# A change to a kernel

A Trainium2 kernel in Tile for eight cores. Each change is traced through the code before it is run; then its result is given, and at the end why.

## The inputs

From the reference program:

~~~python
D_MODEL = 1024
BATCH = 1
SEQ = 1024
DEPTH = 2
N_META = 16
N_MIXERS = 2
RMS_EPS = 1e-6
MLA_HEADS = 8
QK_NOPE = 128
QK_ROPE = 64
V_HEAD = 128
Q_LORA = 384
KV_LORA = 256
MLA_WIDTH = MLA_HEADS * V_HEAD
ROPE_BASE = 10000.0
Q_BLOCK = 128
MASK_VALUE = -1e30
LRU_WIDTH = 1024
LRU_BLOCKS = 4
LRU_BLOCK = LRU_WIDTH // LRU_BLOCKS
CONV_WIDTH = 4
LRU_C = 8.0
kernel_name = 'mla_rglru_interleaved_hybrid'
_drawn_inputs = setup_float32
def setup_float32(seed: int = 0) -> dict:
    key = jax.random.key(0)
    ks = jax.random.split(key, 24)
    n_a = (DEPTH + 1) // 2
    n_b = DEPTH // 2
    d = D_MODEL
    f32 = jnp.float32
    def nrm(k, shape, fan_in):
        return jax.random.normal(k, shape, f32) * (fan_in ** -0.5)
    def gain(k, shape):
        return 1.0 + 0.01 * jax.random.normal(k, shape, f32)
    a_in_cols = Q_LORA + KV_LORA + QK_ROPE + MLA_WIDTH
    u0 = jax.random.uniform(ks[17], (n_b, LRU_WIDTH), f32, minval=0.9, maxval=0.999)
    s0 = u0 ** (1.0 / LRU_C)
    lam = jnp.log(s0) - jnp.log1p(-s0)
    return {
        'x': jax.random.normal(ks[0], (BATCH, SEQ, d), f32),
        'meta_tokens': jax.random.normal(ks[1], (N_META, d), f32),
        'a_norm_g': gain(ks[2], (n_a, d)),
        'a_w_in': nrm(ks[3], (n_a, d, a_in_cols), d),
        'a_q_norm_g': gain(ks[4], (n_a, Q_LORA)),
        'a_kv_norm_g': gain(ks[5], (n_a, KV_LORA)),
        'a_w_uq': nrm(ks[6], (n_a, Q_LORA, MLA_HEADS * (QK_NOPE + QK_ROPE)), Q_LORA),
        'a_w_ukv': nrm(ks[7], (n_a, KV_LORA, MLA_HEADS * (QK_NOPE + V_HEAD)), KV_LORA),
        'a_w_out': nrm(ks[8], (n_a, MLA_WIDTH, d), MLA_WIDTH),
        'b_norm_g': gain(ks[9], (n_b, d)),
        'b_w_in': nrm(ks[10], (n_b, d, 2 * LRU_WIDTH), d),
        'b_conv_w': nrm(ks[11], (n_b, CONV_WIDTH, LRU_WIDTH), CONV_WIDTH),
        'b_conv_b': 0.01 * jax.random.normal(ks[12], (n_b, LRU_WIDTH), f32),
        'b_w_rg': nrm(ks[13], (n_b, LRU_BLOCKS, LRU_BLOCK, LRU_BLOCK), LRU_BLOCK),
        'b_b_rg': 0.01 * jax.random.normal(ks[14], (n_b, LRU_WIDTH), f32),
        'b_w_ig': nrm(ks[15], (n_b, LRU_BLOCKS, LRU_BLOCK, LRU_BLOCK), LRU_BLOCK),
        'b_b_ig': 0.01 * jax.random.normal(ks[16], (n_b, LRU_WIDTH), f32),
        'b_lam': lam,
        'b_w_out': nrm(ks[18], (n_b, LRU_WIDTH, d), LRU_WIDTH),
        'final_norm_g': gain(ks[19], (d,)),
    }
def setup_float32(seed=0):
    import zlib
    import numpy as np
    out = dict(_drawn_inputs(seed))
    spreads = {}
    factors = {'a_norm_g': 8.0,
     'a_q_norm_g': 8.0,
     'a_kv_norm_g': 8.0,
     'b_norm_g': 40.448,
     'b_b_rg': 64.0,
     'b_b_ig': 64.0,
     'final_norm_g': 181.113,
     'b_conv_b': 41.364}
    for name, (base, spread) in spreads.items():
        noise = np.random.default_rng([zlib.crc32(name.encode()), seed]).standard_normal(out[name].shape)
        drawn = base * np.exp(spread * noise) if base else spread * noise
        out[name] = __import__('jax').numpy.asarray(drawn.astype(out[name].dtype))
    for name, factor in factors.items():
        out[name] = (out[name] * factor).astype(out[name].dtype)
    return out
def setup_inputs():
    return {k: jnp.asarray(v).astype(jnp.bfloat16) for k, v in setup_float32(0).items()}
~~~

## The kernel

This version passes the check below.

~~~python
from contextlib import ExitStack
import numpy as np
from concourse import mybir, bass
from concourse.libnrt import PhysicalAddress, get_dma_mask_from_physical, logical_to_physical_core_id
BF = mybir.dt.bfloat16
F16 = mybir.dt.float16
F32 = mybir.dt.float32
ALU = mybir.AluOpType
AF = mybir.ActivationFunctionType
AX = mybir.AxisListType
G = [list(range(8))]
ALLAX = ("core_a", "core_b", "hbm")
W = 144
EPS = 1e-6
SC = 192.0 ** -0.5
def input_shard_spec():
    return {
        "a_w_uq": (None, None, ALLAX),
        "a_w_ukv": (None, None, ALLAX),
    }
def _rope_rows(pos):
    inv = 10000.0 ** (-np.arange(0, 64, 2, dtype=np.float64) / 64)
    ang = np.outer(inv, pos.astype(np.float64))
    c, s = np.cos(ang), np.sin(ang)
    cos = np.concatenate([c, c], 0)
    sin = np.concatenate([-s, s], 0)
    return cos, sin
def _consts():
    pc = np.zeros((8, 128, 330), np.float16)
    for r in range(8):
        cos, sin = _rope_rows(np.arange(128 * r, 128 * r + W))
        pc[r, :, 0:W] = np.concatenate([cos, cos], 0)
        pc[r, :, W:2 * W] = np.concatenate([sin, sin], 0)
        m = (np.arange(8) < r).astype(np.float32)
        ma = m.copy(); ma[0] = 0
        mb = 1 - m; mb[0] = 0
        pc[r, 0:16, 288:304] = np.eye(16) * float(r != 0)
        pc[r, 32:48, 288:304] = np.eye(16) * float(r == 0)
        pc[r, :, 304:312] = ma
        pc[r, :, 312:320] = mb
        pc[r, :, 320:328] = m
        pc[r, :, 328] = float(r == 0)
    cos, sin = _rope_rows(np.arange(1040))
    qt = np.concatenate([cos, sin], 0).astype(np.float16)
    ca = np.zeros((128, 400), np.float32)
    ca[:, 0:128] = np.eye(128)
    q, k = np.meshgrid(np.arange(128), np.arange(128), indexing="ij")
    ca[:, 128:256] = np.where(k <= q, 0, -1e30)
    ca[:, 256:384] = 1.0
    q, k = np.meshgrid(np.arange(128), np.arange(16), indexing="ij")
    ca[:, 384:400] = np.where((q < 112) | (k <= q - 112), 0, -1e30)
    return pc, qt, ca
def kernel(tc, ins, outs):
    nc = tc.nc
    out = outs[0]
    pcn, qtn, can = _consts()
    import ml_dtypes
    pc_d = nc.inline_tensor(pcn, "pc_tab")
    qt_d = nc.inline_tensor(qtn, "qt_tab")
    ca_d = nc.inline_tensor(can.astype(ml_dtypes.bfloat16), "ca_tab")
    V, S, P, T, D = nc.vector, nc.scalar, nc.gpsimd, nc.tensor, nc.sync
    with tc.sbuf_pool(name="sb", bufs=1) as sb, tc.sbuf_pool(name="wk", bufs=2) as wk, \
            tc.psum_pool(name="ps", bufs=1) as ps:
        def st(shape, dt, name):
            return sb.tile(shape, dt, name=name)
        paS = ExitStack()
        pa = paS.enter_context(tc.sbuf_pool(name="pa", bufs=1))
        def sA(shape, dt, name):
            return pa.tile(shape, dt, name=name)
        def sB(shape, dt, name):
            return pb_.tile(shape, dt, name=name)
        def psS():
            return ps.tile([128, 1024], F32, name="pS", tag="pS", bufs=3)
        def psX():
            return ps.tile([128, 512], F32, name="pX", tag="pX", bufs=1)
        def psT():
            return ps.tile([128, 1024], F16, name="pT", tag="pT", bufs=1)
        rot = [0]
        def psG():
            rot[0] += 1
            return psS() if rot[0] % 4 else psX()
        def behind(load, trig):
            tc.add_manual_dep(load.ins, trig.ins.name, SYNC, reason="bulk load behind the exchange")
        onr = st([128, W], F16, "onr")
        P.memset(onr[:], 1.0)
        wz = st([128, 512], BF, "wz")
        V.memset(wz[:], 0.0)
        def warm(n):
            pw = psX()
            for _ in range(n):
                T.matmul(pw[:], lhsT=wz[:, 0:128], rhs=wz[:], start=True, stop=True)
        warm(18)
        class Act:
            users, cur = [], None
            def __getattr__(self, n):
                return getattr(nc.scalar, n)
            def activation(self, out, in_, func, **k):
                r = nc.scalar.activation(out, in_, func, **k)
                if func in (AF.Ln, AF.Exp, AF.Tanh, AF.Sqrt):
                    tc.add_manual_dep(r.ins, Act.cur.ins.name, NOSYNC, reason="act table")
                    Act.users.append(r)
                return r
            def table(self, name):
                r = nc.scalar.preload_act_table_set(name)
                for u in Act.users:
                    tc.add_manual_dep(r.ins, u.ins.name, NOSYNC, reason="act table")
                Act.users, Act.cur = [], r
        S = Act()
        SYNC = mybir.DependencyInfo(mybir.DependencyClass.Sync, mybir.DependencyReason.DATA)
        NOSYNC = mybir.DependencyInfo(mybir.DependencyClass.NoSync, mybir.DependencyReason.DATA)
        epc = st([128, 8], F32, "epc")
        for i_, v_ in enumerate((1024 * EPS, 384 * EPS, 256 * EPS, float(np.log(32.0)), EPS)):
            V.memset(epc[:, i_:i_ + 1], v_)
        def rsqrt(dst, src, e, b=None):
            S.activation(dst, src, AF.Ln, bias=epc[:, e:e + 1])
            if b is None:
                S.activation(dst, dst, AF.Exp, scale=-0.5)
            else:
                S.activation(dst, dst, AF.Exp, scale=-0.5, bias=epc[:, b:b + 1])
        pid = nc.sync.partition_id()
        xs = st([128, 1024], BF, "xs")
        xh = st([128, 1024], BF, "xh")
        V.memset(xh[:], 0.0)
        wina = sA([128, 8, 1728], BF, "wina")
        wina_v = ins["a_w_in"].rearrange("o (k p) n -> p (o k) n", p=128)
        S.dma_start(out=xh[32:48, :], in_=ins["meta_tokens"][:, :])
        S.dma_start(out=wina[:, 0:4, 384:704], in_=wina_v[:, 0:4, 384:704])
        x = ins["x"]
        D.dma_start(out=xs[:], in_=x[0, bass.ds(pid * 128, 128), :])
        pc = st([128, 330], F16, "pc")
        D.dma_start(out=xh[0:16, :], in_=x[0, bass.ds((pid * 128 + 1008) % 1024, 16), :])
        ca = st([128, 400], BF, "ca")
        prm = sA([128, 128], BF, "prm")
        prm2 = sA([128, 128], BF, "prm2")
        P.memset(prm[:], 0.0)
        P.memset(prm2[:], 0.0)
        brow = st([128, 2048], BF, "brow")
        rows = {}
        def prow(tile, eng, ti, names):
            off = 0
            for nm, n in names:
                src = ins[nm]
                if nm == "b_conv_w":
                    src = src.rearrange("o j (k p) -> (o j k) p", p=128)
                else:
                    src = src.rearrange("o (k p) -> (o k) p", p=128)
                eng.dma_start(out=tile[off:off + n, :], in_=src)
                rows[nm] = (ti, off, n)
                off += n
        prow(prm, P, 0, [("a_norm_g", 8), ("a_q_norm_g", 3), ("a_kv_norm_g", 2)])
        S.dma_start(out=ca[:], in_=ca_d[:, :])
        S.table("natural_log_exp_and_others")
        D.dma_start(out=pc[:], in_=pc_d[bass.ds(pid, 1), :, :].rearrange("o p c -> p (o c)"))
        prow(prm2, P, 1, [("b_norm_g", 8), ("b_conv_w", 32), ("b_conv_b", 8), ("b_lam", 8)])
        P.memset(brow[:], 0.0)
        P.dma_start(out=brow[0:1, 0:1024], in_=ins["b_b_rg"][:, :])
        P.dma_start(out=brow[0:1, 1024:2048], in_=ins["b_b_ig"][:, :])
        D.dma_start(out=wina[:, 4:8, 384:704], in_=wina_v[:, 4:8, 384:704])
        D.dma_start(out=wina[:, :, 0:384], in_=wina_v[:, :, 0:384])
        wukv = sA([128, 2, 256], BF, "wukv")
        D.dma_start(out=wukv[:], in_=ins["a_w_ukv"].rearrange("o (k p) n -> p (o k) n", p=128))
        wuq = sA([128, 3, 256], BF, "wuq")
        D.dma_start(out=wuq[:, :, 0:192], in_=ins["a_w_uq"].rearrange("o (k p) n -> p (o k) n", p=128))
        qt = sA([128, 1040], F16, "qt")
        D.dma_start(out=qt[:], in_=qt_d[:, :])
        D.dma_start(out=wina[:, :, 704:1088], in_=wina_v[:, :, 704:1088])
        D.dma_start(out=wina[:, :, 1088:1472], in_=wina_v[:, :, 1088:1472])
        wouta = st([128, 8, 1024], BF, "wouta")
        winb = st([128, 8, 2048], BF, "winb")
        winb_v = ins["b_w_in"].rearrange("o (k p) n -> p (o k) n", p=128)
        wrg = st([128, 8, 256], BF, "wrg")
        wig = st([128, 8, 256], BF, "wig")
        identb = ca[:, 0:128]
        ones = ca[:, 256:384]
        id16 = st([128, 128], F16, "id16")
        V.tensor_copy(id16[:], identb)
        is0 = st([128, 1], F32, "is0")
        V.tensor_copy(is0[:], pc[:, 328:329])
        pps = psG()
        T.matmul(pps[:, 0:128], lhsT=prm[:], rhs=identb, start=True, stop=True)
        prmT = st([128, 128], F32, "prmT")
        V.tensor_copy(prmT[:, 0:16], pps[:, 0:16])
        prmT2 = st([128, 128], F32, "prmT2")
        def pcol(nm):
            t, o, n = rows[nm]
            return (prmT, prmT2)[t][:, o:o + n]
        gqs = st([128, 5], F32, "gqs")
        V.tensor_scalar(gqs[:, 0:3], pcol("a_q_norm_g"), float(384 ** 0.5), None, ALU.mult)
        V.tensor_scalar(gqs[:, 3:5], pcol("a_kv_norm_g"), float(256 ** 0.5), None, ALU.mult)
        wkr = sA([128, 8, 256], BF, "wkr")
        P.tensor_copy(wkr[:, :, 0:64], wina[:, :, 640:704])
        V.tensor_copy(wkr[:, :, 64:128], wina[:, :, 640:704])
        for o, e_ in ((128, V), (192, P)):
            e_.tensor_copy(wkr[:, :, o:o + 32], wina[:, :, 672:704])
            e_.tensor_copy(wkr[:, :, o + 32:o + 64], wina[:, :, 640:672])
        junk = st([128, 1024], BF, "junk")
        junk2 = sA([128, 1024], BF, "junk2")
        ss = st([128, 4], F32, "ss")
        xn = sA([128, 1024], F16, "xn")
        xnh = sA([128, 1024], F16, "xnh")
        S.activation(junk[:], xs[:], AF.Square, accum_out=ss[:, 0:1])
        rsqrt(ss[:, 2:3], ss[:, 0:1], 0, 3)
        V.tensor_scalar(xn[:], xs[:], ss[:, 2:3], None, ALU.mult)
        ssh = st([128, 2], F32, "ssh")
        V.scalar_tensor_tensor(junk2[:, 0:512], xh[:, 0:512], 1.0, xh[:, 0:512], ALU.mult, ALU.mult, accum_out=ssh[:, 0:1])
        S.activation(junk2[:, 512:1024], xh[:, 512:1024], AF.Square, accum_out=ssh[:, 1:2])
        V.tensor_tensor(ss[:, 1:2], ssh[:, 0:1], ssh[:, 1:2], ALU.add)
        rsqrt(ss[:, 3:4], ss[:, 1:2], 0, 3)
        V.tensor_scalar(xnh[:], xh[:], ss[:, 3:4], None, ALU.mult)
        hnT = sA([128, 8, W], F16, "hnT")
        ga = pcol("a_norm_g")
        def groups(n):
            k = 0
            while k < n:
                yield k, min(3, n - k)
                k += 3
        def gview(pt, n):
            return pt[:, 0:n * W].rearrange("p (k t) -> p k t", t=W)
        for k0, n in groups(8):
            pt = psG()
            for i in range(n):
                k = k0 + i
                T.matmul(pt[:, i * W + 16:(i + 1) * W], lhsT=xn[:, k * 128:(k + 1) * 128], rhs=id16[:], start=True, stop=True)
                T.matmul(pt[:, i * W:i * W + 16], lhsT=xnh[:, k * 128:(k + 1) * 128], rhs=pc[:, 288:304], start=True, stop=True)
            V.tensor_tensor(hnT[:, k0:k0 + n, :], gview(pt, n), ga[:, k0:k0 + n].unsqueeze(2).to_broadcast([128, n, W]), ALU.mult)
        lat = sA([128, 6, W], F16, "lat")
        def latent(cols, w, nt):
            pt = psG()
            for i in range(nt):
                for k in range(8):
                    T.matmul(pt[:, i * W:(i + 1) * W], lhsT=w[:, k, cols + i * 128:cols + (i + 1) * 128], rhs=hnT[:, k, :],
                             start=(k == 0), stop=(k == 7))
            return pt
        def latnorm(pt, n, dst, gcol, dim):
            sq = wk.tile([128, 3, W], BF, name="sq")
            S.activation(sq[:, 0:n, :], gview(pt, n), AF.Square)
            pb = psX()
            for i in range(n):
                T.matmul(pb[:, 0:W], lhsT=ones, rhs=sq[:, i, :], start=(i == 0), stop=(i == n - 1))
            rs = wk.tile([128, W], F32, name="rs")
            rsqrt(rs[:], pb[:, 0:W], {384: 1, 256: 2}[dim])
            for i in range(n):
                V.scalar_tensor_tensor(lat[:, dst + i, :], pt[:, i * W:(i + 1) * W], gqs[:, gcol + i:gcol + i + 1], rs[:], ALU.mult, ALU.mult)
        latk = lat[:, 3:6, :].rearrange("p k t -> p (k t)")
        latq = lat[:, 0:3, :].rearrange("p k t -> p (k t)")
        gatk = sA([128, 8, 3 * W], F16, "gatk")
        gatq = sA([128, 8, 3 * W], F16, "gatq")
        ALLG = dict(replica_groups=G, shared_outs=[gatk[:], gatq[:]], sems=2)
        pkv = latent(384, wina, 2)
        pkr = latent(0, wkr, 2)
        latnorm(pkv, 2, 3, 3, 256)
        kt1 = sA([128, W], F32, "kt1")
        kt2 = sA([128, W], F32, "kt2")
        V.tensor_tensor(kt1[:], pkr[:, 0:W], pc[:, 0:W], ALU.mult)
        V.tensor_tensor(kt2[:], pkr[:, W:2 * W], pc[:, W:2 * W], ALU.mult)
        V.tensor_tensor(lat[:, 5, :], kt1[:], kt2[:], ALU.add)
        with tc.collective(**ALLG) as cc:
            nk = cc.remote_dma_broadcast_einops(gatk[:], latk, remote_sem=cc.sems[0], repeat="R p f -> S p R f")
            pq = latent(0, wina, 3)
            latnorm(pq, 3, 0, 0, 384)
            nq = cc.remote_dma_broadcast_einops(gatq[:], latq, remote_sem=cc.sems[1], repeat="R p f -> S p R f")
            cc.wait_inc(cc.sems[0], nk, acquire=[gatk[:]])
            cc.wait_inc(cc.sems[1], nq, acquire=[gatq[:]])
        tq = cc.triggers[-1]
        behind(D.dma_start(out=wina[:, :, 1472:1728], in_=wina_v[:, :, 1472:1728]), tq)
        behind(D.dma_start(out=wouta[:], in_=ins["a_w_out"].rearrange("o (k p) n -> p (o k) n", p=128)), tq)
        behind(D.dma_start(out=winb[:, :, 0:1024], in_=winb_v[:, :, 0:1024]), tq)
        behind(D.dma_start(out=wrg[:], in_=ins["b_w_rg"].rearrange("o g (kk p) j -> p (o g kk) j", p=128)), tq)
        behind(D.dma_start(out=wig[:], in_=ins["b_w_ig"].rearrange("o g (kk p) j -> p (o g kk) j", p=128)), tq)
        V.tensor_copy(wuq[:, :, 192:224], wuq[:, :, 160:192])
        V.tensor_copy(wuq[:, :, 224:256], wuq[:, :, 128:160])
        pps2 = psG()
        T.matmul(pps2[:, 0:128], lhsT=prm2[:], rhs=identb, start=True, stop=True)
        V.tensor_copy(prmT2[:], pps2[:, 0:128])
        gb32 = st([128, 8], F32, "gb32")
        V.tensor_scalar(gb32[:], pcol("b_norm_g"), 32.0, None, ALU.mult)
        convd = st([128, 32, 128], BF, "convd")
        cw = pcol("b_conv_w")
        for j in range(4):
            P.tensor_tensor(convd[:, 8 * j:8 * j + 8, :], identb.unsqueeze(1).to_broadcast([128, 8, 128]),
                            cw[:, 8 * j:8 * j + 8].unsqueeze(2).to_broadcast([128, 8, 128]), ALU.mult)
        S.table("exp_and_others")
        gsil = sA([128, 8, W], F16, "gsil")
        def gate(k0, n, pt=None):
            pt = psG() if pt is None else pt
            for i in range(n):
                for k in range(8):
                    c = 704 + (k0 + i) * 128
                    T.matmul(pt[:, i * W:(i + 1) * W], lhsT=wina[:, k, c:c + 128], rhs=hnT[:, k, :], start=(k == 0), stop=(k == 7))
            th = wk.tile([128, 3, W], F32, name="th")
            S.activation(th[:, 0:n, :], gview(pt, n), AF.Tanh, scale=0.5)
            V.tensor_scalar(th[:, 0:n, :], th[:, 0:n, :], 0.5, 0.5, ALU.mult, ALU.add)
            V.tensor_tensor(gsil[:, k0:k0 + n, :], gview(pt, n), th[:, 0:n, :], ALU.mult)
        gate(0, 3)
        gate(3, 3)
        gk = gatk[:].rearrange("p r (k t) -> p r k t", t=W)
        gq = gatq[:].rearrange("p r (k t) -> p r k t", t=W)
        qn = sA([128, 1152], F16, "qn")
        qr = sA([128, 1152], F16, "qr")
        kn = sA([128, 1040], F16, "kn")
        kr = sA([128, 1040], F16, "kr")
        P.memset(qn[:, 0:112], 0.0)
        P.memset(qr[:, 0:112], 0.0)
        vv = sA([128, 9, 129], F16, "vv")
        P.memset(vv[:, :, 128:129], 1.0)
        prob = [sA([128, 1152], F16, f"prob{i}") for i in range(4)]
        for p_ in prob:
            P.memset(p_[:, 0:112], 0.0)
        gm = sA([128, 2, 128], F16, "gm")
        P.memset(gm[:], 0.0)
        orh = sA([128, 8, 128], F16, "orh")
        P.memset(orh[:], 0.0)
        V.tensor_copy(gm[:, :, 112:128], gk[:, 0, 0:2, 0:16])
        V.tensor_copy(kr[:, 0:16], gk[:, 0, 2, 0:16])
        V.tensor_copy(kr[:, 16:1040].rearrange("p (r t) -> p r t", t=128), gk[:, :, 2, 16:W])
        for c in range(2):
            pt = psG()
            for i in range(2):
                T.matmul(pt[:, 0:512], lhsT=wukv[:, i, 0:128], rhs=gk[:, 4 * c:4 * c + 4, i, 16:W], start=(i == 0), stop=(i == 1))
            S.copy(kn[:, 16 + 512 * c:16 + 512 * c + 512], pt[:, 0:512])
        for c in range(3):
            pt = psG()
            bl = range(1 + 4 * c, min(9, 5 + 4 * c)) if c < 2 else [0]
            for n_, b in enumerate(bl):
                for i in range(2):
                    l = gm[:, i, :] if b == 0 else gk[:, b - 1, i, 16:W]
                    T.matmul(pt[:, n_ * 128:(n_ + 1) * 128], lhsT=l, rhs=wukv[:, i, 128:256], start=(i == 0), stop=(i == 1))
            nb = len(bl)
            V.tensor_copy(vv[:, bl[0]:bl[0] + nb, 0:128], pt[:, 0:nb * 128].rearrange("p (b d) -> p b d", d=128))
        pm = psG()
        for i in range(2):
            T.matmul(pm[:, 0:16], lhsT=wukv[:, i, 0:128], rhs=gk[:, 0, i, 0:16], start=(i == 0), stop=(i == 1))
        S.copy(kn[:, 0:16], pm[:, 0:16])
        def qproj(c):
            pt = psG()
            for i in range(3):
                T.matmul(pt[:, 0:512], lhsT=wuq[:, i, 0:128], rhs=gq[:, 4 * c:4 * c + 4, i, 16:W], start=(i == 0), stop=(i == 2))
            S.copy(qn[:, 128 + 512 * c:128 + 512 * c + 512], pt[:, 0:512])
            pt = psG()
            for i in range(3):
                T.matmul(pt[:, 0:512], lhsT=wuq[:, i, 128:256], rhs=gq[:, 4 * c:4 * c + 4, i, 16:W], start=(i == 0), stop=(i == 2))
            V.tensor_tensor(qr[:, 128 + 512 * c:128 + 512 * c + 512], pt[:, 0:512], qt[:, 16 + 512 * c:16 + 512 * c + 512], ALU.mult)
        ob = sA([128, 9, 128], F16, "ob")
        order = [8, 7, 6, 5, 4, 3, 2, 1, 0]
        mxs = {}
        exps = {}
        def smm(t):
            i = order[t]
            K = 16 + 128 * i
            pr = prob[t % 4]
            sS = psS()
            ql_ = qn[:, 128 * i:128 * i + 128]
            qr_ = qr[:, 128 * i:128 * i + 128]
            d0 = K - 128 if i else 0
            mx = wk.tile([128, 8], F32, name="mx", bufs=5)
            mxs[t] = mx
            chunks = ([(0, 16, ps.tile([128, 512], F32, name="pTx", tag="pT", bufs=1)[:, 0:16])] if K > 1024 else [])
            o = 16 if chunks else 0
            for a in range(o, K, 512):
                b = min(a + 512, K)
                chunks.append((a, b, sS[:, a - o:b - o]))
            for ci, (a, b, sv) in enumerate(chunks):
                m0, m1 = max(a, d0), min(b, K)
                hasm = m1 > m0
                T.matmul(sv, lhsT=ql_, rhs=kn[:, a:b], start=True, stop=False)
                T.matmul(sv, lhsT=qr_, rhs=kr[:, a:b], start=False, stop=not hasm)
                if hasm:
                    mk = ca[:, 128 + m0 - d0:128 + m1 - d0] if i else ca[:, 384:400]
                    T.matmul(sv[:, m0 - a:m1 - a], lhsT=identb, rhs=mk, start=False, stop=True)
            n = len(chunks)
            for ci, (a, b, sv) in enumerate(chunks):
                V.tensor_reduce(mx[:, ci:ci + 1], sv, AX.X, ALU.max)
            if n == 3:
                V.tensor_tensor(mx[:, 0:1], mx[:, 0:1], mx[:, 1:2], ALU.max)
            if n == 1:
                V.tensor_scalar(mx[:, 4:5], mx[:, 0:1], -SC, None, ALU.mult)
            else:
                V.tensor_scalar(mx[:, 4:5], mx[:, 0:1], mx[:, n - 1:n], -SC, ALU.max, ALU.mult)
            exps[t] = [(pr[:, 112 + o:112 + K], sS[:, 0:K - o])] + ([(pr[:, 112:128], chunks[0][2])] if o else [])
        def sexp(t):
            for dst, src in exps[t]:
                S.activation(dst, src, AF.Exp, bias=mxs[t][:, 4:5], scale=SC)
        def transp(t):
            i = order[t]
            pr = prob[t % 4]
            pts = wk.tile([128, 1152], F16, name="pts", bufs=3)
            for c0, c1 in ((0, min(8, i + 1)), (8, i + 1)):
                if c1 <= c0:
                    continue
                pT = psT()
                for b in range(c0, c1):
                    T.transpose(pT[:, (b - c0) * 128:(b - c0 + 1) * 128], pr[:, b * 128:(b + 1) * 128], id16[:])
                h = (c0 + c1 + 1) // 2 if c1 - c0 > 3 else c1
                for b0, b1, e_ in ((c0, h, V.tensor_copy), (h, c1, S.copy if i > 3 else V.tensor_copy)):
                    if b1 > b0:
                        e_(pts[:, b0 * 128:b1 * 128], pT[:, (b0 - c0) * 128:(b1 - c0) * 128])
            return pts
        def pv(t, pts):
            i = order[t]
            mx = mxs[t]
            po = psX()
            for b in range(i + 1):
                T.matmul(po[:, 0:129], lhsT=pts[:, b * 128:(b + 1) * 128], rhs=vv[:, b, :], start=(b == 0), stop=(b == i))
            V.reciprocal(mx[:, 5:6], po[:, 128:129])
            if i > 2:
                return S.activation(ob[:, i, :], po[:, 0:128], AF.Copy, scale=mx[:, 5:6])
            return V.tensor_scalar(ob[:, i, :], po[:, 0:128], mx[:, 5:6], None, ALU.mult)
        def steps():
            prev = None
            for t in range(9):
                pts = transp(t)
                if prev is not None:
                    pv(t - 1, prev)
                if t + 3 < 9:
                    smm(t + 3)
                    sexp(t + 3)
                prev = pts
            return pv(8, prev)
        with tc.manual_schedule(engines={mybir.EngineType.PE, mybir.EngineType.DVE, mybir.EngineType.Activation}):
            qproj(1)
            smm(0)
            qproj(0)
            pm = psX()
            for i in range(3):
                T.matmul(pm[:, 16:32], lhsT=wuq[:, i, 0:128], rhs=gq[:, 0, i, 0:16], start=(i == 0), stop=(i == 2))
            for i in range(3):
                T.matmul(pm[:, 32:48], lhsT=wuq[:, i, 128:256], rhs=gq[:, 0, i, 0:16], start=(i == 0), stop=(i == 2))
            S.copy(qn[:, 112:128], pm[:, 16:32])
            V.tensor_tensor(qr[:, 112:128], pm[:, 32:48], qt[:, 0:16], ALU.mult)
            sexp(0)
            smm(1)
            sexp(1)
            smm(2)
            sexp(2)
            gate(6, 2, psX())
            last = steps()
        orx = sA([128, 8, 128], F16, "orx")
        with tc.collective(replica_groups=G, shared_outs=[orx[:], orh[96:128]], sems=1) as cc:
            n1 = cc.remote_dma_broadcast_einops(orx[:], ob[:, 1:9, :], remote_sem=cc.sems[0], rearrange="R p S f -> S p R f")
            n2 = cc.remote_dma_broadcast_einops(orh[96:128], ob[96:128, 0:8, :], remote_sem=cc.sems[0], rearrange="R p S f -> S p R f")
            cc.wait_inc(cc.sems[0], n1 + n2, acquire=[orx[:], orh[96:128]])
        behind(D.dma_start(out=winb[:, :, 1024:2048], in_=winb_v[:, :, 1024:2048]), cc.triggers[-1])
        S.table("natural_log_exp_and_others")
        yT = sA([128, 8, W], F16, "yT")
        for k0, n in groups(8):
            pt = psG()
            for i in range(n):
                k = k0 + i
                T.matmul(pt[:, i * W + 16:(i + 1) * W], lhsT=orx[:, k, :], rhs=id16[:], start=True, stop=True)
                T.matmul(pt[:, i * W:i * W + 16], lhsT=orh[:, k, :], rhs=id16[:, 112:128], start=True, stop=True)
            V.tensor_tensor(yT[:, k0:k0 + n, :], gview(pt, n), gsil[:, k0:k0 + n, :], ALU.mult)
        hg = st([128, 8, W], BF, "hg")
        h1b = st([128, 8, 128], BF, "h1b")
        sq1 = sA([128, 8, W], BF, "sq1")
        for k0, n in groups(8):
            pt = psG()
            for i in range(n):
                k = k0 + i
                o = slice(i * W, (i + 1) * W)
                for r in range(8):
                    T.matmul(pt[:, o], lhsT=wouta[:, r, k * 128:(k + 1) * 128], rhs=yT[:, r, :], start=(r == 0), stop=False)
                T.matmul(pt[:, i * W + 16:(i + 1) * W], lhsT=xs[:, k * 128:(k + 1) * 128], rhs=identb, start=False, stop=False)
                T.matmul(pt[:, i * W:i * W + 16], lhsT=xh[:, k * 128:(k + 1) * 128], rhs=pc[:, 288:304], start=False, stop=True)
            pv = gview(pt, n)
            V.tensor_tensor(hg[:, k0:k0 + n, :], pv, gb32[:, k0:k0 + n].unsqueeze(2).to_broadcast([128, n, W]), ALU.mult)
            S.activation(sq1[:, k0:k0 + n, :], pv, AF.Square)
            S.copy(h1b[:, k0:k0 + n, :], pv[:, :, 16:W])
        lam = pcol("b_lam")
        l1 = st([128, 8], F32, "l1")
        l2 = st([128, 8], F32, "l2")
        l3 = st([128, 8], F32, "l3")
        l4 = st([128, 8], F32, "l4")
        sp2 = st([128, 8], F32, "sp2")
        sp0 = V.scalar_tensor_tensor(l1[:], lam, -1.0, lam, ALU.mult, ALU.min)
        tc.add_manual_dep(sp0.ins, last.ins.name, NOSYNC, reason="after the attention")
        S.activation(l1[:], l1[:], AF.Exp)
        V.tensor_scalar(l2[:], l1[:], 1.0, None, ALU.add)
        S.activation(l3[:], l2[:], AF.Ln)
        V.tensor_scalar(l4[:], l2[:], 1.0, None, ALU.is_equal)
        V.tensor_tensor(l3[:], l3[:], l4[:], ALU.add)
        V.scalar_tensor_tensor(l2[:], l2[:], 1.0, l4[:], ALU.subtract, ALU.add)
        V.reciprocal(l2[:], l2[:])
        V.tensor_tensor(l3[:], l3[:], l2[:], ALU.mult)
        V.tensor_tensor(l3[:], l3[:], l1[:], ALU.mult)
        V.tensor_scalar(l4[:], lam, -1.0, 0.0, ALU.mult, ALU.max)
        V.tensor_tensor(l3[:], l3[:], l4[:], ALU.add)
        V.tensor_scalar(sp2[:], l3[:], 4.0, None, ALU.mult)
        pb = psX()
        for k in range(8):
            T.matmul(pb[:, 0:W], lhsT=ones, rhs=sq1[:, k, :], start=(k == 0), stop=(k == 7))
        rs1 = st([128, W], F32, "rs1")
        rsqrt(rs1[:], pb[:, 0:W], 0)
        S.table("exp_and_others")
        paS.close()
        paS = ExitStack()
        pb_ = paS.enter_context(tc.sbuf_pool(name="pb", bufs=1, reuse_waits="tile"))
        woutb = sB([128, 8, 1024], BF, "woutb")
        gfin = sB([128, 1024], BF, "gfin")
        D.dma_start(out=woutb[:], in_=ins["b_w_out"].rearrange("o (k p) n -> p (o k) n", p=128))
        D.dma_start(out=gfin[:], in_=ins["final_norm_g"][:].partition_broadcast(128))
        up = sB([128, 8, 3 + W], F16, "up")
        P.memset(up[:, :, 0:3], 0.0)
        zer = sB([128, 128], F32, "zer")
        P.memset(zer[:], 0.0)
        gs2 = sB([128, 8, 128], BF, "gs2")
        og = sB([128, 8, 1024], BF, "og")
        P.memset(og[:], 0.0)
        def rsb(n):
            return rs1[:].unsqueeze(1).to_broadcast([128, n, W])
        def ugroup(k0, n):
            pt = psG()
            for i in range(n):
                for k in range(8):
                    c = (k0 + i) * 128
                    T.matmul(pt[:, i * W:(i + 1) * W], lhsT=winb[:, k, c:c + 128], rhs=hg[:, k, :], start=(k == 0), stop=(k == 7))
            V.tensor_tensor(up[:, k0:k0 + n, 3:3 + W], gview(pt, n), rsb(n), ALU.mult)
        def ggroup(h):
            pt = psG()
            for i in range(4):
                for k in range(8):
                    c = 1024 + (4 * h + i) * 128
                    T.matmul(pt[:, i * 128:(i + 1) * 128], lhsT=winb[:, k, c:c + 128], rhs=hg[:, k, 16:W], start=(k == 0), stop=(k == 7))
            gz = wk.tile([128, 4, 128], F32, name="gz")
            V.scalar_tensor_tensor(gz[:], pt[:, 0:512].rearrange("p (k t) -> p k t", t=128), 0.5,
                                   rs1[:, 16:W].unsqueeze(1).to_broadcast([128, 4, 128]), ALU.mult, ALU.mult)
            th = wk.tile([128, 4, 128], F32, name="thg")
            S.activation(th[:], gz[:], AF.Tanh)
            V.scalar_tensor_tensor(gs2[:, 4 * h:4 * h + 4, :], th[:], 1.0, gz[:], ALU.add, ALU.mult)
        for k0, n in groups(8):
            ugroup(k0, n)
        ggroup(0)
        uc = sB([128, 8, W], F16, "uc")
        cb = pcol("b_conv_b")
        for k0, n in groups(8):
            pt = psG()
            for i in range(n):
                k = k0 + i
                for j in range(4):
                    T.matmul(pt[:, i * W:(i + 1) * W], lhsT=convd[:, 8 * j + k, :], rhs=up[:, k, j:j + W], start=(j == 0), stop=(j == 3))
            V.tensor_tensor(uc[:, k0:k0 + n, :], gview(pt, n), cb[:, k0:k0 + n].unsqueeze(2).to_broadcast([128, n, W]), ALU.add)
        zz = sB([128, 8, W], F32, "zz")
        aa = sB([128, 8, W], F32, "aa")
        thi = sB([128, 8, W], F16, "thi")
        tt = sB([128, 8, W], F32, "tt")
        bb = sB([128, 8, W], F32, "bb")
        sr = sB([128, 8], F32, "sr")
        def gates(w, off, k0, n):
            pt = psG()
            for i in range(n):
                m = k0 + i
                g_ = m // 2
                for kk in range(2):
                    T.matmul(pt[:, i * W:(i + 1) * W], lhsT=w[:, 2 * g_ + kk, (m % 2) * 128:(m % 2) * 128 + 128], rhs=uc[:, 2 * g_ + kk, :],
                             start=(kk == 0), stop=False)
                T.matmul(pt[:, i * W:(i + 1) * W], lhsT=brow[:, off + m * 128:off + (m + 1) * 128], rhs=onr[:], start=False, stop=True)
            return pt
        for k0, n in groups(8):
            pt = gates(wrg, 0, k0, n)
            thr = wk.tile([128, 3, W], F32, name="thr")
            S.activation(thr[:, 0:n, :], gview(pt, n), AF.Tanh, scale=0.5)
            V.scalar_tensor_tensor(zz[:, k0:k0 + n, :], thr[:, 0:n, :], 1.0, sp2[:, k0:k0 + n].unsqueeze(2).to_broadcast([128, n, W]), ALU.add, ALU.mult)
            S.activation(tt[:, k0:k0 + n, :], zz[:, k0:k0 + n, :], AF.Tanh, scale=0.5)
            S.activation(aa[:, k0:k0 + n, :], zz[:, k0:k0 + n, :], AF.Exp, scale=-1.0)
        ggroup(1)
        for k0, n in groups(8):
            pt = gates(wig, 1024, k0, n)
            S.activation(thi[:, k0:k0 + n, :], gview(pt, n), AF.Tanh, scale=0.5)
            V.scalar_tensor_tensor(bb[:, k0:k0 + n, :], thi[:, k0:k0 + n, :], 1.0, uc[:, k0:k0 + n, :], ALU.add, ALU.mult)
        V.tensor_reduce(sr[:], zz[:, :, 16:W], AX.X, ALU.add)
        stat = sB([128, 16], F32, "stat")
        S.activation(stat[:, 0:8], sr[:], AF.Exp, scale=-1.0)
        S.table("sqrt_and_others")
        hh = sB([128, 8, W], F32, "hh")
        cu = sB([128, 8, 128], F32, "cu")
        for k0, n in groups(8):
            kk = slice(k0, k0 + n)
            sq_ = wk.tile([128, 3, W], F32, name="sqt")
            S.activation(sq_[:, 0:n, :], tt[:, kk, :], AF.Sqrt, scale=0.25)
            V.scalar_tensor_tensor(sq_[:, 0:n, :], aa[:, kk, :], 1.0, sq_[:, 0:n, :], ALU.add, ALU.mult)
            P.memset(sq_[:, 0:n, 0:1], 0.5)
            P.tensor_scalar(sq_[:, 0:n, 0:16], sq_[:, 0:n, 0:16], is0[:, 0:1], None, ALU.mult)
            V.tensor_tensor(bb[:, kk, :], bb[:, kk, :], sq_[:, 0:n, :], ALU.mult)
            for m in range(k0, k0 + n):
                V.tensor_tensor_scan(hh[:, m, :], aa[:, m, :], bb[:, m, :], 0.0, ALU.mult, ALU.add)
        V.tensor_copy(stat[:, 8:16], hh[:, :, W - 1:W].rearrange("p m o -> p (m o)"))
        gst = sB([128, 8, 16], F32, "gst")
        with tc.collective(replica_groups=G, shared_outs=[gst[:]], sems=1) as cc:
            n = cc.remote_dma_broadcast_einops(gst[:], stat[:], remote_sem=cc.sems[0], repeat="R p f -> S p R f")
            cc.wait_inc(cc.sems[0], n, acquire=[gst[:]])
        for m in range(8):
            V.tensor_tensor_scan(cu[:, m, :], aa[:, m, 16:W], zer[:], 1.0, ALU.mult, ALU.add)
        gA = gst[:, :, 0:8].rearrange("p r m -> p m r")
        gH = gst[:, :, 8:16].rearrange("p r m -> p m r")
        a2 = sB([128, 8, 8], F32, "a2")
        h2 = sB([128, 8, 8], F32, "h2")
        v64 = lambda o: pc[:, o:o + 8].unsqueeze(1).to_broadcast([128, 8, 8])
        V.tensor_tensor(a2[:], gA, v64(304), ALU.mult)
        V.tensor_tensor(a2[:], a2[:], v64(312), ALU.add)
        V.tensor_tensor(h2[:], gH, v64(320), ALU.mult)
        cs = sB([128, 8, 8], F32, "cs")
        V.tensor_tensor_scan(cs[:].rearrange("p m r -> p (m r)"), a2[:].rearrange("p m r -> p (m r)"),
                             h2[:].rearrange("p m r -> p (m r)"), 0.0, ALU.mult, ALU.add)
        y2 = sB([128, 8, 128], BF, "y2")
        po = psS()
        for k in range(8):
            T.matmul(po[:, k * 128:(k + 1) * 128], lhsT=h1b[:, k, :], rhs=identb, start=(k % 4 == 0), stop=False, skip_group_check=True)
        for m in range(8):
            V.scalar_tensor_tensor(cu[:, m, :], cu[:, m, :], cs[:, m, 7:8], hh[:, m, 16:W], ALU.mult, ALU.add)
            V.tensor_tensor(y2[:, m, :], cu[:, m, :], gs2[:, m, :], ALU.mult)
            for c in range(2):
                T.matmul(po[:, c * 512:(c + 1) * 512], lhsT=y2[:, m, :], rhs=woutb[:, m, c * 512:(c + 1) * 512], start=False, stop=(m == 7), skip_group_check=True)
        ss2 = sB([128, 2], F32, "ss2")
        pg = sB([128, 1024], F32, "pg")
        S.activation(junk[:], po[:], AF.Square, accum_out=ss2[:, 0:1])
        V.tensor_tensor(pg[:], po[:], gfin[:], ALU.mult)
        S.activation(ss2[:, 1:2], ss2[:, 0:1], AF.Sqrt, scale=1.0 / 1024, bias=epc[:, 4:5])
        V.reciprocal(ss2[:, 1:2], ss2[:, 1:2])
        ow = sB([128, 1024], BF, "ow")
        V.tensor_scalar(ow[:], pg[:], ss2[:, 1:2], None, ALU.mult)
        outr = out[0].rearrange("(r p) f -> p r f", p=128)
        with tc.collective(replica_groups=G, shared_outs=[og[:]], sems=2) as cc:
            for arm in tc.SwitchCoreId([mybir.EngineType.Pool], n=256):
                lg = arm.logical
                rk = lg % 8
                ph = logical_to_physical_core_id(lg - lg % 8, arm.node_id_4, trn_type="TRN2")
                dst = PhysicalAddress.from_phys(ph)
                mask = get_dma_mask_from_physical(arm.pa.phys, ph)
                cc.remote_dma(og[:, rk, :], ow[:], remote_sem=cc.sems[rk // 4], pid=dst.pnc, routing_id=arm.pa.rid, dma_engine_mask=mask)
                if rk == 0:
                    for h in range(2):
                        total = 0
                        for q in range(4 * h, 4 * h + 4):
                            pq_ = logical_to_physical_core_id(lg - lg % 8 + q, arm.node_id_4, trn_type="TRN2")
                            total += bin(get_dma_mask_from_physical(pq_, ph)).count("1")
                        cc.wait_inc(cc.sems[h], total, acquire=[og[:, 4 * h:4 * h + 4, :]])
        D.dma_start(out=outr[:, 0:4], in_=og[:, 0:4])
        S.dma_start(out=outr[:, 4:8], in_=og[:, 4:8])
        paS.close()
~~~

## The check

Each version is built for the chip and then run in the instruction-level simulator with its race detector on. The run must end, and the outputs must be finite and agree with the reference within bounds. A version can fail by a data race, a semaphore race, a deadlock, NaN or inf, wrong values, a read of memory that it has not written, or a refusal by the build. The simulator fills memory that was never written with NaN and refuses most reads of bytes that still belong to an earlier tile. Tile gives a tile its slot at its first write; tiles of one tag take their slots in the order in which the code first writes them, while other ready work may be reordered; a deadlock over slots is found when the kernel is built. The race detector takes semaphore waits and drains, with what follows from them, as order. Queue order serves between TensorE's matmuls and transposes, except in the row-tile case below; on another engine it does not order a compute instruction's write after an earlier compute instruction's read, whatever the distance. It also counts as data races, when nothing orders them, two engines on one PSUM bank and 32-partition quadrant, reads included; two matmuls from different row tiles of one tiling mode into one bank and quadrant; and two Pool instructions in which different Q7 cores both read or both write the same 16 partitions, the cores being counted from each operand's start partition. A wait on an engine's compute instruction covers its earlier compute instructions. Most reads of SBUF or PSUM bytes last written under another tensor's name are refused, padding included.

## Change 1, to the kernel above

~~~diff
--- before.py
+++ after.py
@@ -281,18 +281,20 @@
                             cw[:, 8 * j:8 * j + 8].unsqueeze(2).to_broadcast([128, 8, 128]), ALU.mult)
         S.table("exp_and_others")
         gsil = sA([128, 8, W], F16, "gsil")
-        def gate(k0, n, pt=None):
+        def gmm(k0, n, pt=None):
             pt = psG() if pt is None else pt
             for i in range(n):
                 for k in range(8):
                     c = 704 + (k0 + i) * 128
                     T.matmul(pt[:, i * W:(i + 1) * W], lhsT=wina[:, k, c:c + 128], rhs=hnT[:, k, :], start=(k == 0), stop=(k == 7))
+            return k0, n, pt
+        def gsilu(k0, n, pt):
             th = wk.tile([128, 3, W], F32, name="th")
             S.activation(th[:, 0:n, :], gview(pt, n), AF.Tanh, scale=0.5)
             V.tensor_scalar(th[:, 0:n, :], th[:, 0:n, :], 0.5, 0.5, ALU.mult, ALU.add)
             V.tensor_tensor(gsil[:, k0:k0 + n, :], gview(pt, n), th[:, 0:n, :], ALU.mult)
-        gate(0, 3)
-        gate(3, 3)
+        gsilu(*gmm(0, 3))
+        gsilu(*gmm(3, 3))
         gk = gatk[:].rearrange("p r (k t) -> p r k t", t=W)
         gq = gatq[:].rearrange("p r (k t) -> p r k t", t=W)
         qn = sA([128, 1152], F16, "qn")
@@ -306,6 +308,8 @@
         prob = [sA([128, 1152], F16, f"prob{i}") for i in range(4)]
         for p_ in prob:
             P.memset(p_[:, 0:112], 0.0)
+        probm = sA([128, 768], F16, "probm")
+        P.memset(probm[:], 0.0)
         gm = sA([128, 2, 128], F16, "gm")
         P.memset(gm[:], 0.0)
         orh = sA([128, 8, 128], F16, "orh")
@@ -341,84 +345,102 @@
                 T.matmul(pt[:, 0:512], lhsT=wuq[:, i, 128:256], rhs=gq[:, 4 * c:4 * c + 4, i, 16:W], start=(i == 0), stop=(i == 2))
             V.tensor_tensor(qr[:, 128 + 512 * c:128 + 512 * c + 512], pt[:, 0:512], qt[:, 16 + 512 * c:16 + 512 * c + 512], ALU.mult)
         ob = sA([128, 9, 128], F16, "ob")
-        order = [8, 7, 6, 5, 4, 3, 2, 1, 0]
-        mxs = {}
-        exps = {}
+        grp = [[8], [7], [6], [5], [4], [3], [0, 1, 2]]
+        mxs, exps = {}, {}
         def smm(t):
-            i = order[t]
-            K = 16 + 128 * i
-            pr = prob[t % 4]
             sS = psS()
-            ql_ = qn[:, 128 * i:128 * i + 128]
-            qr_ = qr[:, 128 * i:128 * i + 128]
-            d0 = K - 128 if i else 0
-            mx = wk.tile([128, 8], F32, name="mx", bufs=5)
+            mx = wk.tile([128, 12], F32, name="mx", bufs=5)
             mxs[t] = mx
-            chunks = ([(0, 16, ps.tile([128, 512], F32, name="pTx", tag="pT", bufs=1)[:, 0:16])] if K > 1024 else [])
-            o = 16 if chunks else 0
-            for a in range(o, K, 512):
-                b = min(a + 512, K)
-                chunks.append((a, b, sS[:, a - o:b - o]))
-            for ci, (a, b, sv) in enumerate(chunks):
-                m0, m1 = max(a, d0), min(b, K)
-                hasm = m1 > m0
-                T.matmul(sv, lhsT=ql_, rhs=kn[:, a:b], start=True, stop=False)
-                T.matmul(sv, lhsT=qr_, rhs=kr[:, a:b], start=False, stop=not hasm)
-                if hasm:
-                    mk = ca[:, 128 + m0 - d0:128 + m1 - d0] if i else ca[:, 384:400]
-                    T.matmul(sv[:, m0 - a:m1 - a], lhsT=identb, rhs=mk, start=False, stop=True)
-            n = len(chunks)
-            for ci, (a, b, sv) in enumerate(chunks):
+            exps[t] = []
+            if len(grp[t]) > 1:
+                pr, off, poff = probm, 0, 0
+            else:
+                pr, off, poff = prob[t % 4], 0, 0
+            reds = []
+            for n_, i in enumerate(grp[t]):
+                K = 16 + 128 * i
+                ql_ = qn[:, 128 * i:128 * i + 128]
+                qr_ = qr[:, 128 * i:128 * i + 128]
+                d0 = K - 128 if i else 0
+                chunks = []
+                o = 16 if K > 1024 else 0
+                if o:
+                    chunks.append((0, 16, ps.tile([128, 512], F32, name="pTx", tag="pT", bufs=1)[:, 0:16]))
+                for a in range(o, K, 512):
+                    b = min(a + 512, K)
+                    chunks.append((a, b, sS[:, off + a - o:off + b - o]))
+                for (a, b, sv) in chunks:
+                    m0, m1 = max(a, d0), min(b, K)
+                    hasm = m1 > m0
+                    T.matmul(sv, lhsT=ql_, rhs=kn[:, a:b], start=True, stop=False)
+                    T.matmul(sv, lhsT=qr_, rhs=kr[:, a:b], start=False, stop=not hasm)
+                    if hasm:
+                        mk = ca[:, 128 + m0 - d0:128 + m1 - d0] if i else ca[:, 384:400]
+                        T.matmul(sv[:, m0 - a:m1 - a], lhsT=identb, rhs=mk, start=False, stop=True)
+                reds += [sv for (_, _, sv) in chunks]
+                exps[t].append((n_, pr[:, poff + 112 + o:poff + 112 + K], sS[:, off:off + K - o]))
+                if o:
+                    exps[t].append((n_, pr[:, poff + 112:poff + 128], chunks[0][2]))
+                off += K
+                poff += 128 * (i + 1)
+            n = len(reds)
+            for ci, sv in enumerate(reds):
                 V.tensor_reduce(mx[:, ci:ci + 1], sv, AX.X, ALU.max)
+            if len(grp[t]) > 1:
+                V.tensor_scalar(mx[:, 4:4 + n], mx[:, 0:n], -SC, None, ALU.mult)
+                return
             if n == 3:
                 V.tensor_tensor(mx[:, 0:1], mx[:, 0:1], mx[:, 1:2], ALU.max)
             if n == 1:
                 V.tensor_scalar(mx[:, 4:5], mx[:, 0:1], -SC, None, ALU.mult)
             else:
                 V.tensor_scalar(mx[:, 4:5], mx[:, 0:1], mx[:, n - 1:n], -SC, ALU.max, ALU.mult)
-            exps[t] = [(pr[:, 112 + o:112 + K], sS[:, 0:K - o])] + ([(pr[:, 112:128], chunks[0][2])] if o else [])
         def sexp(t):
-            for dst, src in exps[t]:
-                S.activation(dst, src, AF.Exp, bias=mxs[t][:, 4:5], scale=SC)
+            for n_, dst, src in exps[t]:
+                S.activation(dst, src, AF.Exp, bias=mxs[t][:, 4 + n_:5 + n_], scale=SC)
         def transp(t):
-            i = order[t]
-            pr = prob[t % 4]
+            nb = sum(i + 1 for i in grp[t])
+            pr = probm if len(grp[t]) > 1 else prob[t % 4]
             pts = wk.tile([128, 1152], F16, name="pts", bufs=3)
-            for c0, c1 in ((0, min(8, i + 1)), (8, i + 1)):
-                if c1 <= c0:
-                    continue
-                pT = psT()
+            banks = [(0, min(8, nb), psT())]
+            if nb > 8:
+                banks.append((8, nb, ps.tile([128, 1024], F16, name="pXt", tag="pX", bufs=1)))
+            for c0, c1, pT in banks:
                 for b in range(c0, c1):
                     T.transpose(pT[:, (b - c0) * 128:(b - c0 + 1) * 128], pr[:, b * 128:(b + 1) * 128], id16[:])
-                h = (c0 + c1 + 1) // 2 if c1 - c0 > 3 else c1
-                for b0, b1, e_ in ((c0, h, V.tensor_copy), (h, c1, S.copy if i > 3 else V.tensor_copy)):
-                    if b1 > b0:
-                        e_(pts[:, b0 * 128:b1 * 128], pT[:, (b0 - c0) * 128:(b1 - c0) * 128])
+            for c0, c1, pT in banks:
+                V.tensor_copy(pts[:, c0 * 128:c1 * 128], pT[:, 0:(c1 - c0) * 128])
             return pts
         def pv(t, pts):
-            i = order[t]
             mx = mxs[t]
+            n = len(grp[t])
             po = psX()
-            for b in range(i + 1):
-                T.matmul(po[:, 0:129], lhsT=pts[:, b * 128:(b + 1) * 128], rhs=vv[:, b, :], start=(b == 0), stop=(b == i))
-            V.reciprocal(mx[:, 5:6], po[:, 128:129])
-            if i > 2:
-                return S.activation(ob[:, i, :], po[:, 0:128], AF.Copy, scale=mx[:, 5:6])
-            return V.tensor_scalar(ob[:, i, :], po[:, 0:128], mx[:, 5:6], None, ALU.mult)
+            c = 0
+            for n_, i in enumerate(grp[t]):
+                for b in range(i + 1):
+                    T.matmul(po[:, n_ * 129:(n_ + 1) * 129], lhsT=pts[:, c * 128:(c + 1) * 128], rhs=vv[:, b, :], start=(b == 0), stop=(b == i))
+                    c += 1
+            p3 = po[:, 0:n * 129].rearrange("p (n d) -> p n d", d=129)
+            V.reciprocal(mx[:, 8:8 + n], p3[:, :, 128])
+            if n == 1:
+                i = grp[t][0]
+                r = S.activation(ob[:, i, :], po[:, 0:128], AF.Copy, scale=mx[:, 8:9])
+                Act.users.append(r)
+                return r
+            return V.tensor_tensor(ob[:, 0:3, :], p3[:, :, 0:128], mx[:, 8:8 + n].unsqueeze(2).to_broadcast([128, n, 128]), ALU.mult)
         def steps():
             prev = None
-            for t in range(9):
+            for t in range(7):
                 pts = transp(t)
                 if prev is not None:
                     pv(t - 1, prev)
-                if t + 3 < 9:
+                if t + 3 < 7:
                     smm(t + 3)
                     sexp(t + 3)
                 prev = pts
-            return pv(8, prev)
+            return pv(6, prev)
         with tc.manual_schedule(engines={mybir.EngineType.PE, mybir.EngineType.DVE, mybir.EngineType.Activation}):
             qproj(1)
-            smm(0)
             qproj(0)
             pm = psX()
             for i in range(3):
@@ -427,13 +449,14 @@
                 T.matmul(pm[:, 32:48], lhsT=wuq[:, i, 128:256], rhs=gq[:, 0, i, 0:16], start=(i == 0), stop=(i == 2))
             S.copy(qn[:, 112:128], pm[:, 16:32])
             V.tensor_tensor(qr[:, 112:128], pm[:, 32:48], qt[:, 0:16], ALU.mult)
+            smm(0)
+            smm(1)
             sexp(0)
-            smm(1)
+            smm(2)
             sexp(1)
-            smm(2)
             sexp(2)
-            gate(6, 2, psX())
             last = steps()
+            gsilu(*gmm(6, 2))
         orx = sA([128, 8, 128], F16, "orx")
         with tc.collective(replica_groups=G, shared_outs=[orx[:], orh[96:128]], sems=1) as cc:
             n1 = cc.remote_dma_broadcast_einops(orx[:], ob[:, 1:9, :], remote_sem=cc.sems[0], rearrange="R p S f -> S p R f")
~~~

### Trace

1. The diff, hunk by hunk.
   - `gate` splits into `gmm` (PE into a `psG` tile) and `gsilu` (`th`, `gsil`).
   - New `probm` [128,768] F16 in pool pa, with a Pool memset.
   - `order` becomes `grp`, seven steps, the last of which is [0,1,2]. `mx` widens to 12 columns. `smm`, `sexp`, `transp` and `pv` are rewritten over pS, pT, pX, `prob`, `probm`, `pts` and `ob`. A tile `pXt` joins tag pX. `Act.users` gains the Copy activations.
   - `smm(0)` moves after `qproj(0)`, the first smm/sexp calls are reordered, and gate 6..7 moves after `steps()` and takes `psG()` in place of `psX()`.

2. SBUF space, in bytes per partition rounded to 32.
   - sb: the large tiles are winb 32768, wouta 16384, convd 8192, wrg and wig 8192, brow 4096. With the small ones the sum is 85120.
   - wk: sq 1728, rs 1152, th 3456, mx 5×64=320, pts 6912, gz 4096, thg 4096, thr 3456, sqt 3456, which gives 28672.
   - pa: wina 27648, gatk and gatq 13824, four prob 9216, wkr 4096 and the rest give 96192 without `probm`, 97728 with it.
   - The total is 211520. The Trainium skill's SBUF page gives about 208 KiB usable, so about 1,300 bytes remain. Growth is 1536+160. Allocations by the builder that are not printed could eat the rest; the printed lines show a fit. Pool pb is smaller than pa and opens after it closes.

3. `smm(0)`, i=8: K=1040, o=16. Chunks are (0,16) in `pTx`, (16,528) at `sS[:, 0:512]`, and (528,1040) at `sS[:, 512:1024]`. d0=912, so the mask covers columns 912..1040 of the last chunk, 128 wide. reds has three entries, folded as before into `mx[:, 4:5]`. The exps are `pr[:, 128:1152]` from `sS[:, 0:1024]` and `pr[:, 112:128]` from `pTx`. These equal the old slices.

4. A middle trip, t=4, i=4: K=528, chunks (0,512) and (512,528), d0=400. The mask hits 400..512 and 512..528. `prob[0]` is reused: `sexp(4)` writes 112..640 after `transp(0)` has read it, a dependency that Tile records. Columns 0..112 keep their memset zeros.

5. The last trip, t=6. K is 16, 144, 272; off is 0, 16, 160, ending at 432, within one bank of 512 fp32. poff is 0, 128, 384. Writes into `probm` are 112:128, 240:384, 496:768; gaps 0:112, 128:240 and 384:496 hold `P.memset(probm[:], 0.0)`. All 768 columns are defined under this name before the transposes.

6. Do three groups in one bank break accumulation? Each group opens with `start=True`, which clears the bank's bits but not its data, per the skill's PSUM page. The groups run one after another: i=0 is finished with its mask matmul before i=1 starts. No open group loses its bits. The same holds in `pv`, where three sums sit at columns 0, 129 and 258, ending at 387.

7. Could a reduce meet a PE write in that bank? The reduces follow all the matmuls in code, and Tile serializes a same-bank pair of engines within a tensor. The exps need `mx[:, 4:4 + n]`, which DVE writes after its last reduce, so ACT and DVE do not overlap there. Here n=3, each block has one chunk, so `mx` columns 0:3, 4:7 and 8:11 line up with n_ 0, 1, 2.

8. `transp(0)`: nb=9 gives blocks 0..7 in pT and block 8 in `pXt`, 2048 bytes, one bank. The `psT()` slot is taken at its first write, after `pTx` has been read by the reduce and by `sexp(0)`; both precede in code. `pXt` needs `pm` released by `S.copy(qn[:, 112:128], ...)` and the DVE multiply, both earlier. Only the first 128 columns of `pXt` are written and read. For t=6, nb=6 and the copy fills `pts[:, 0:768]`; no wider read follows.

9. Can the slots deadlock? PE order is smm(0), smm(1), smm(2), transp(0), smm(3), transp(1), pv(0), smm(4). `smm(3)` needs the first pS slot, freed by DVE reduces and `sexp(0)`, both already issued. `pv(0)` needs pX from `pXt`, freed by a DVE copy before it. `pv(1)` needs `po` read by the ACT Copy, which sits before `sexp(4)`; that Copy waits only on DVE's reciprocal and PE's pv(0). At the end, transp(6), pv(5), pv(6), then `gmm`. No wait points forward. `mx` has five slots and at most four live sets; `pts` has three and two live.

10. Rotation of `psG`: calls through `qproj(0)` number 20, so `gmm(6, 2)` is the 21st and takes pS. Later calls shift by one. The yT and hg tiles are each consumed before the next `psX` need; `pb=psX()` does not coexist with a held `psG` tile that must outlive it. That question closes.

11. `pv` operands: `p3[:, :, 128]` is [128,n] with step 129, matching `mx[:, 8:8 + n]`. The final `tensor_tensor` has one PSUM input and one SBUF broadcast, legal for VectorE. c walks 0; 1,2; 3,4,5, equal to poff/128 plus b. The zero rows of block 0 meet zero probabilities, so the ones column counts only real keys. `ob` 0..2 are filled, and 3..8 come from the ACT Copy before the broadcast reads them.

12. Gate move: `wina` 1472..1728 is loaded behind `tq`, and `gsil[:, 6:8]` is written before the yT reads. Tanh still runs under exp_and_others: `S.table("natural_log_exp_and_others")` depends on every user, this Tanh included. The extra Copy users add order on ACT only. `last` is a DVE instruction, and `sp0` follows it.

13. Pool neighbours: `P.memset(probm[:], 0.0)` starts at partition 0 like those beside it, so each core keeps its own 16 partitions.

14. Weighing: no fault is found. The riskiest new access is the packed group in one pS bank with its `probm` reads; it closes by the sequential start flags and the full memset. The residual doubt is the about 1,300 bytes of SBUF headroom. The forecast is that the version should pass.

Verdict before the run: it passes the check (chance of passing: 83 in 100).

### Result

The version passed the check.

## Why change 1 passed

A near version deadlocked:

~~~text
concourse.bass_interp.DeadlockException: Deadlock detected!
Tile pXt_561 (needed by I-570, InstMatmult from kernel.py::410) is waiting for a slot of tag 'pX' of pool 'ps' (bufs=1); all of that tag's slots are held by pX_540.
If the tiles on a line above must be live at the same time, raise bufs= for their tag or give some of them another tag.
Core 0, ins I-572, InstTensorCopy from kernel.py::412 deadlocked waiting for instruction I-570, InstMatmult from kernel.py::410 to complete in instruction I-572
Core 0, ins I-575, InstTensorScalarPtr from kernel.py::294 deadlocked waiting for instruction I-572, InstTensorCopy from kernel.py::412 to start in instruction I-575
[cut]
~~~

From that version to this one:

~~~diff
--- before.py
+++ after.py
@@ -433,6 +433,4 @@
             for t in range(7):
                 pts = transp(t)
-                if t == 0:
-                    gsilu(*g6)
                 if prev is not None:
                     pv(t - 1, prev)
@@ -456,8 +454,8 @@
             sexp(0)
             smm(2)
-            g6 = gmm(6, 2, psX())
             sexp(1)
             sexp(2)
             last = steps()
+            gsilu(*gmm(6, 2))
         orx = sA([128, 8, 128], F16, "orx")
         with tc.collective(replica_groups=G, shared_outs=[orx[:], orh[96:128]], sems=1) as cc:
~~~

The fragile place is the single-slot tag `pX` (`bufs=1`). `transp(0)` has `nb` = 9, so it also needs `pXt` of tag `pX`.

In this version the earlier `pX` tile is `pm`. Its readers `S.copy(qn[:, 112:128], ...)` and the multiply into `qr[:, 112:128]` stand before `smm(0)`. Gate 6..7 comes after `steps()` as `gsilu(*gmm(6, 2))`, and its 21st `psG` call takes `pS`, so it holds no `pX` slot during attention.

The near version ran `g6 = gmm(6, 2, psX())` before `steps()` and read it only at `gsilu(*g6)`, after `transp(0)`. The message says `pXt_561`, needed by I-570, waits while `pX_540` holds the slot; `pX_540` is the `g6` tile, since no other `pX` tile is written between `pm` and `pXt`. The copy I-572 waits for I-570, and I-575, which the hunk header's line count places at the `V.tensor_scalar` in `gsilu` (line 294), waits for I-572 to start. The reader that would free the slot stands behind the copy in DVE's hand-fixed order under `tc.manual_schedule`, so the loop closes.

The rule is that a one-slot tag's next tile waits until the previous tile's readers finish; it comes from the message and the code's `bufs=1`. The deadlock is found while building, so no program reaches a chip.

The trace in hindsight. The forecast was right. Steps 8 and 9 decided it: step 8 shows `pXt` following `pm`, whose readers stand earlier in code, and step 9 finds "No wait points forward". Step 10 supports them: 20 `psG` calls precede `gmm(6, 2)`, so the 21st takes `pS`. The sums recount: 85120 + 28672 + 97728 = 211520, leaving about 1,300 bytes of about 208 KiB. Step 2 rested on an unseen point, what else the builder allocates, and the pass settles that the kernel fits. Step 14 named the packed `probm` group as the riskiest access; the near version broke at the `pX` slot instead, which the steps had already closed.

To carry over. When a change makes a new tile share a one-slot PSUM tag under a manual schedule, check that every reader of the tag's previous tile is issued, on its own engine, before any instruction there that waits for the new tile.
